# A change to a kernel

A Trainium2 kernel in raw Bass. Each change is traced through the code before it is run; then its result is given, and at the end why.

## The inputs

From the reference program:

~~~python
D_MODEL = 2048
BATCH = 1
SEQ = 256
DEPTH = 1
CTX_LEN = 256
GRID_W = 64
N_MIXERS = 3
MIXER_NA = 0
MIXER_GMLP = 1
MIXER_CONV = 2
NA_HEADS = 16
HEAD_DIM = D_MODEL // NA_HEADS
WIN_H = 8
WIN_W = 16
QROWS = 2
GM_WIDTH = 2 * D_MODEL
GM_GROUPS = 16
GM_GROUP_DIM = GM_WIDTH // GM_GROUPS
GM_CHUNK = 128
FFN_DIM = 5504
N_MOD = 6
EPS = 1e-6
H_A = 8
DQK_A = 128
DV_A = 256
D_A = H_A * DV_A
QK_A = H_A * DQK_A
CHUNK = 64
CONV_K = 4
H_B = 16
D_NOPE = 128
D_ROPE = 64
D_HQK = D_NOPE + D_ROPE
D_VB = 128
D_B = H_B * D_VB
Q_LORA = 512
KV_LORA = 512
Q_BLOCK = 128
ROPE_THETA = 10000.0
NEG_INF = -1e30
SPLIT_SIZES = (QK_A, QK_A, D_A, D_A, H_A, H_A, D_A, Q_LORA, KV_LORA, D_ROPE, D_B, D_MODEL, D_MODEL)
N_IN = sum(SPLIT_SIZES)
_drawn_inputs = setup_inputs
def setup_inputs(seed=0):
    out = dict(first_inputs(seed))
    for name, value in second_inputs(seed + 1).items():
        if name != "x":
            out[name + "_2"] = value
    return out
def setup_inputs(seed=0):
    import zlib
    import numpy as np
    out = dict(_drawn_inputs(seed))
    spreads = {}
    factors = {'norm_mix_g': 8.0,
     'b_ada': 2.739,
     'na_q_g': 8.0,
     'na_k_g': 8.0,
     'na_rpb': 8.0,
     'ffn_conv_b': 8.0,
     'norm_g_2': 8.0,
     'mlstm_norm_g_2': 8.0,
     'q_lat_g_2': 8.0,
     'kv_lat_g_2': 8.0,
     'q_norm_g_2': 8.0,
     'k_norm_g_2': 8.0}
    for name, (base, spread) in spreads.items():
        noise = np.random.default_rng([zlib.crc32(name.encode()), seed]).standard_normal(out[name].shape)
        drawn = base * np.exp(spread * noise) if base else spread * noise
        out[name] = __import__('jax').numpy.asarray(drawn.astype(out[name].dtype))
    for name, factor in factors.items():
        out[name] = (out[name] * factor).astype(out[name].dtype)
    return out
~~~

## The kernel

This version passes the check below. Parts that the changes do not touch are left out, as marked.

~~~python
import numpy as np
import concourse.bass as bass
import concourse.mybir as mybir
F32 = mybir.dt.float32
F32R = mybir.dt.float32r
I32 = mybir.dt.int32
ALU = mybir.AluOpType
ACT = mybir.ActivationFunctionType
AX = mybir.AxisListType.X
T = 256
D = 2048
KC = 16
# ... lines 13 to 15 left out
ADA_W = 1024
NRAW = 5
# ... lines 18 to 24 stand in the diff
    parts, rem = [], TWO_PI
    for bits in (5, 17):
# ... lines 27 to 40 left out
    def wait_ge(self, sem, val):
        if val > self.seen.get(id(sem), 0):
            self.seen[id(sem)] = val
            self.engine.wait_ge(sem, val)
class Chain:
    def __init__(self, sem):
        self.sem, self.n = sem, 0
    def up(self):
        self.n += 1
        return 1
# ... lines 51 to 66 left out
def products():
    out = []
    def add(name, g, w, segs, k0=0, nk=KC):
        out.append((name, g, k0, nk, mat_tiles(w, segs, k0, nk)))
# ... lines 71 to 93 left out
    for name, g in SECOND:
        if name in cols:
            add(name, g, "w_in", [(cols[name] + 512 * g, 512)])
        else:
# ... lines 98 to 106 stand in the diff
    return out
# ... lines 108 to 111 left out
class Program:
    def __init__(self):
# ... lines 114 to 131 left out
        up = rest[n_wo:n_wo + up0]
# ... lines 133 to 138 left out
        for at in (self.mat_at, self.ada_at, self.chunk_at):
# ... lines 140 to 143 left out
        self.landed, count, before = [], [0] * slots, [None] * slots
# ... lines 145 to 151 left out
        self.steps, self.at, m, self.tile0 = [], {}, 0, []
# ... lines 153 to 160 left out
        for p, (name, g, k0, nk, tiles) in enumerate(self.prods):
# ... lines 162 to 166 left out
            for t in tiles:
# ... lines 168 to 171 left out
                    k += 1
# ... lines 173 to 180 stand in the diff
        self.order, self.use = {}, {}
    def idle(self, name, n):
        for i in range(n):
            self.at[name, i, 0] = len(self.steps)
            self.steps.append(Step("idle", len(self.steps)))
# ... lines 186 to 191 left out
    def put(self, where, plus, job, key, phase, uses=0):
        self.side[self.at[where] + plus].append((job, key, phase, uses))
# ... lines 194 to 204 left out
def schedule():
    P = Program()
# ... lines 207 to 211 left out
        at = ("chunk", 8 * c + 7, 0)
        for phase in range(3):
            P.put(at, 0, "rows", c, phase)
        for ch in (2 * c, 2 * c + 1):
# ... lines 216 to 219 left out
        at = ("chunk", 8 * c + 10, 0) if c < NCH - 1 else ("early", NCH - 2, 0)
        P.put(at, 0, "split", 2 * c + 1, 0)
    at = ("early", NCH - 1, 0)
    P.put(at, 0, "split", KC, 0)
    for job, g in (("k_out", 0), ("k_out", 1), ("q_out", 0), ("q_out", 1)):
        P.put(at, 0, job, g, 0)
    for g in range(8):
        after = ("v", 1, 0) if g == 0 else ("q", g + 1, 0) if g < 7 else ("wo", 0, 0)
# ... lines 228 to 241 left out
        plus = ((3, 4, 5, 6, 8, 9, 17, 18, 20, 21), (23, 24, 25, 26, 27, 28, 35, 36, 38, 39))
# ... lines 243 to 248 left out
        for hh in range(2):
# ... lines 250 to 274 left out
        at = ("tail", 3 + c // 2, 0) if c < 10 else ("up", 0, c - 10)
# ... lines 276 to 278 left out
        nxt = ("down0", 0, 0) if g == 10 else ("down1", 0, 0) if g == 21 else ("up", g + 1, 0)
# ... lines 280 to 282 left out
        for phase, n in ((5, 6), (6, 8), (7, 10)):
# ... lines 284 to 289 left out
        at = ("tail2", 3 + c // 2, 0) if c < 10 else ("small", 0, c - 10)
# ... lines 291 to 299 left out
    for z, nxt in enumerate((("lat", 1, 0), ("mqk", 0, 0))):
# ... lines 301 to 305 left out
    for g in range(4):
        P.put(("mv", g, 0), 0, "m_conv", g, 0)
        for j in range(4):
            P.put(("mv", g, 0), 1 + j, "m_conv", g, 1 + j)
        P.put(("mv", g, 0), 6, "m_conv", g, 5)
# ... lines 311 to 322 stand in the diff
        if name in ("sig", "silu", "out"):
            P.put(nxt, 0, "gate", x, 0)
            P.put(nxt, 1, "gate", x, 1)
# ... lines 326 to 338 left out
        else:
# ... lines 340 to 345 left out
            base = P.at[nxt] + 9
            for hh in range(4):
                step = 9 if g < 3 else 8
# ... lines 349 to 377 stand in the diff
    base = 16512
    def at(name, shape, dt, kb):
        return nc.alloc_sbuf_tensor_at(name, shape, dt, offset=base + int(kb * KB))
    S = {n: nc.alloc_semaphore("s_" + n) for n in SEMS}
# ... lines 382 to 386 left out
    X = at("X", [128, KC, T], F32, 44)
# ... lines 388 to 391 left out
    def const(name, shape, dt=F32):
        n = int(np.prod(shape[1:])) * 4
        t = at(name, shape, dt, used[0])
        used[0] += ((n + 31) // 32 * 32) / KB
        assert used[0] <= 74, (name, used[0])
        return t
    ident = const("ident", [128, 128])
    ones = const("ones", [128, 128])
    means = const("means", [128, 7])
    sel = const("sel", [128, 2])
    m2048, m512, m256, m192, m128 = (means[:, n:n + 1] for n in range(5))
# ... lines 403 to 415 left out
    mg = const("mg", [128, KC])
# ... lines 417 to 420 left out
    gb = const("gb", [8, 2])
    aT = const("aT", [128, 2, 8])
    eT = const("eT", [128, 2, 8])
# ... lines 424 to 429 stand in the diff
    A1 = const("A1", [128, 2, KC])
# ... lines 431 to 433 left out
    XC = at("XC", [128, KC, T], F32, 140)
# ... lines 435 to 453 left out
    CA = [at(f"CA{i}", [128, 2, 512], F32, 154 + 4 * i) for i in range(2)]
# ... lines 455 to 476 stand in the diff
    SQR = at("SQR", [128, 2, T], F32, 195)
    RT = at("RT", [128, 2, T], F32, 197)
    posi = at("posi", [128, T], I32, 199)
# ... lines 480 to 493 stand in the diff
    def use(job, key, phase, more=0):
        return P.use[job, key, phase] + more
# ... lines 496 to 506 stand in the diff
        return g if name == "k" and g < 2 else P.of[name, g] + 1
    def out_sem(name, g):
        if name == "q" and g < 2:
            return S[f"side{g + 1}"]
        return S[f"out{turn(name, g) % 2}"]
    def out_done(name, g):
        return out_sem(name, g), turn(name, g) // 2 + 1
    def result(name, g):
        return PG[turn(name, g) % 2]
    def q_result(g):
        return PS[g + 1][:, :] if g < 2 else result("q", g)[:, 0, :]
    def product_done(name, g):
        if name in ("q", "k") and g < 2:
            n = (("k", 0), ("k", 1), ("q", 0), ("q", 1)).index((name, g))
            return (S["early"], n + 1) if n < 3 else (S["used"], KC)
        return S["used"], P.done(name, g)
# ... lines 523 to 527 left out
        return S["mod_lo"], nth("mod", (z, c), 1)
# ... lines 529 to 535 stand in the diff
    squares = sorted((n, x[1]) for x, n in P.order.items() if (x[0], x[2]) == ("square", 0))
    def flat(a):
        return a.rearrange("p a n -> p (a n)")
    def quad(a):
# ... lines 540 to 545 stand in the diff
        t = plan[i]
# ... lines 547 to 606 left out
    def gpsimd(po):
# ... lines 608 to 617 left out
        for h in range(16):
# ... lines 619 to 621 left out
            for half in range(2):
                src = bass.AP(pad_dram, (h * 15 + 5 - half) * 128, [[1, 64], [128, 6], [1, 64]])
# ... lines 624 to 629 left out
        po.dma_start(fcb[:, :], I["ffn_cb"]).then_inc(S["convw"], 16)
        for g in range(22):
            nb, _ = up_group(g)
            b, n = g % 2, T * nb
            w.wait_ge(S["gated_f"], g + 1)
# ... lines 635 to 640 stand in the diff
                             CSN[:, 0, :].unsqueeze(1).to_broadcast([128, 2, T]), ALU.mult).then_inc(S["lq_cos"], 1)
    def tensor(pe):
        w = Waits(pe)
        def chunk(n):
# ... lines 645 to 651 left out
            src = raw_of(i)
# ... lines 653 to 679 left out
        def operands(name, k):
# ... lines 681 to 695 left out
            if name in ("qr", "qn", "v", "kn", "v2"):
                z = name in ("v2", "kn")
# ... lines 698 to 710 stand in the diff
        def product(step):
            name, g, k0, nk, tiles = P.prods[step.p]
            t = turn(name, g)
            ps = PG[t % 2]
            if step.opens:
                w.wait_ge(S["lo"], step.m + 1)
            if step.first:
# ... lines 718 to 724 stand in the diff
                    dst, cols = ps[:, j // per, n * (j % per):n * (j % per) + n], slice(128 * j, 128 * j + 128)
                    pe.matmul(dst, xh[:, cols], hi, start=step.first and j % per == 0, stop=False, skip_group_check=True)
                    pe.matmul(dst, xl[:, cols], hi, start=False, stop=False, skip_group_check=True)
                    end = pe.matmul(dst, xh[:, cols], lo, start=False, stop=step.last, skip_group_check=True)
            else:
                n = xh.shape[1]
                per = 512 // n
                for j in range((hi.shape[1] + 127) // 128):
                    c0, c1 = 128 * j, min(128 * j + 128, hi.shape[1])
                    dst = ps[0:c1 - c0, j // per, n * (j % per):n * (j % per) + n]
# ... lines 735 to 739 left out
        def spread(u, n):
            w.wait_ge(*free(u))
            pe.matmul(bank(u)[:, 0:128 * n], ones[:, :], flat(DIAG[:, 0:n, :]), start=True, stop=True).then_inc(S["side"], 1)
        def piece(job, key, phase):
# ... lines 744 to 848 left out
            elif job == "mlstm":
                h, g = key, key // 2
                hh, b = h % 2, g % 2
                if phase == 0:
# ... lines 853 to 858 left out
                    w.wait_ge(S["m_qk"], g + 1)
                    w.wait_ge(*free(u + 1))
                    pe.matmul(bank(u + 1)[:, 0:256], k[:, 0:128], q, start=True, stop=False, skip_group_check=True)
                    pe.matmul(bank(u + 1)[:, 256:384], k[:, 128:256], q[:, 128:256], start=False, stop=True,
                              skip_group_check=True).then_inc(S["side"], 1)
# ... lines 864 to 896 stand in the diff
                pe.matmul(ps[:, :], rot[:, :], flat(LQR[key % 2][:, :, :]), start=True, stop=True).then_inc(S["side"], 1)
            elif (job, phase) in (("qn_out", 1), ("kn_out", 1)):
                k_side = job == "kn_out"
                w.wait_ge(S["kn_sq" if k_side else "qn_sq"], key + 1)
# ... lines 901 to 918 left out
            elif job == "mla":
                h, g = key, key // 4
                hh, b = h % 4, g % 2
                if phase == 0:
# ... lines 923 to 930 left out
                    pe.matmul(ps[:, 0:256], qr[:, 128:256], kr, start=False, stop=False, skip_group_check=True)
                    pe.matmul(ps[:, 256:384], qn[:, 0:128], kn[:, 0:128], start=False, stop=False, skip_group_check=True)
# ... lines 933 to 939 stand in the diff
                    end.then_inc(S["side"], 1)
                elif phase == 7:
# ... lines 942 to 952 stand in the diff
            elif step.kind == "early":
# ... lines 954 to 958 left out
    def scalar(ac):
# ... lines 960 to 972 left out
        def piece(job, key, phase):
# ... lines 974 to 1110 left out
                ac.activation(quad(LTMP[:, :, :]), result("lat", z)[:, :, :], ACT.Copy).then_inc(out_sem("lat", z), 1)
# ... lines 1112 to 1115 left out
            elif (job, phase) == ("m_conv", 0):
# ... lines 1117 to 1124 left out
                end.then_inc(S["m_centre"], 1)
            elif (job, phase) == ("m_conv", 5):
                w.wait_ge(*out_done("mqk", key))
                ac.activation(MQK[key % 2][:, :, :], MQK[key % 2][:, :, :], ACT.Silu).then_inc(S["m_qk"], 1)
            elif (job, phase) == ("mv_out", 0):
# ... lines 1130 to 1136 stand in the diff
                if h >= 1:
                    w.wait_ge(*emptied(use("mlstm", h - 1, 0, 1)))
                w.wait_ge(*emptied(use("small", 0, 3)))
                ac.activation(ME[:, 0:128], MA[:, 0, :], ACT.Exp, bias=aT[:, 0, h:h + 1])
                ac.activation(ME[:, 128:256], bank(u)[:, 128:256], ACT.Exp,
                              bias=aT[:, 0, h:h + 1]).then_inc(emptying(u), 1)
# ... lines 1143 to 1176 stand in the diff
                    w.wait_ge(*full(use("mla", 4 * g - 5, 0)))
                ac.activation(LQR[b][:, :, :], src, ACT.Copy, scale=gr[:, 0:1]).then_inc(out_sem("qr", g), 1)
# ... lines 1179 to 1197 left out
                ac.activation(LV[b][:, :, :], result("v2", g)[:, :, :], ACT.Copy).then_inc(out_sem("v2", g), 1)
            elif job == "mla":
# ... lines 1200 to 1202 left out
                if phase == 1:
                    u = use("mla", h, 0)
                    w.wait_ge(S["l_mask"], h + 1)
                    ac.activation(LS[:, 0, :], bank(u)[:, 0:128], ACT.Copy,
                                  scale=RQ[:, b, 2 * hh + 1:2 * hh + 2]).then_inc(emptying(u), 1)
                elif phase == 3:
                    w.wait_ge(S["l_max"], h + 1)
                    ac.activation(LSf[:, 0:256], LSf[:, 0:256], ACT.Exp, bias=s1[:, 8:9], accum_out=s1[:, 10:11])
                    ac.activation(LSf[:, 256:384], LSf[:, 256:384], ACT.Exp, bias=s1[:, 9:10],
                                  accum_out=s1[:, 11:12]).then_inc(S["l_exp"], 1)
                elif phase == 6:
                    u = use("mla", h, 5)
                    w.wait_ge(*full(u))
                    if h >= 1:
                        w.wait_ge(*full(use("mla", h - 1, 7)))
                    ac.activation(flat(LP[:, :, :]), bank(u)[:, 0:384], ACT.Copy).then_inc(emptying(u), 1)
# ... lines 1219 to 1241 stand in the diff
        ac.activation(CSP[:, :, 0:2], CS[:, :, :].rearrange("p z k -> p k z"), ACT.Silu).then_inc(S["silu_c"], 1)
        for s, step in enumerate(steps):
# ... lines 1244 to 1247 left out
    def vector(dv):
# ... lines 1249 to 1263 left out
                dv.tensor_scalar(acc[:, :], raw_of(i), CSs[:, 0, k:k + 1], None, ALU.mult).then_inc(S["ada_dv"], 1)
# ... lines 1265 to 1280 left out
        def rsqrt(src, n, eps, sem=None):
            v, y, a = CV[:, 0, 0:n], CV[:, 1, 0:n], CV[:, 2, 0:n]
            w.wait_ge(S["diag"], written[0])
            w.wait_ge(c.sem, c.n)
            if sem is None:
                dv.tensor_scalar(v, src, eps, 1.0e38, ALU.add, ALU.min).then_inc(c.sem, c.up())
                w.wait_ge(c.sem, c.n)
            else:
                dv.tensor_scalar(v, src, eps, 1.0e38, ALU.add, ALU.min).then_inc(sem[0], 1)
                w.wait_ge(*sem)
            dv.tensor_scalar(y.bitcast(I32), v.bitcast(I32), -0.5, 1597463007.0, ALU.mult,
                             ALU.add).then_inc(c.sem, c.up())
            for _ in range(3):
                w.wait_ge(c.sem, c.n)
                dv.scalar_tensor_tensor(out=a, in0=y, scalar=-0.5, in1=y, op0=ALU.mult,
                                        op1=ALU.mult).then_inc(c.sem, c.up())
                w.wait_ge(c.sem, c.n)
                dv.tensor_tensor(a, a, v, ALU.mult).then_inc(c.sem, c.up())
                w.wait_ge(c.sem, c.n)
                dv.scalar_tensor_tensor(out=y, in0=a, scalar=1.5, in1=y, op0=ALU.add,
                                        op1=ALU.mult).then_inc(c.sem, c.up())
            w.wait_ge(c.sem, c.n)
            return y
        def diag(job, key, cols, n):
            d = written[0]
            assert diag_nth(job, key) == d + 1, (job, key)
            if d:
                w.wait_ge(*full(spreads[d - 1][0]))
            w.wait_ge(*const_done)
            dv.tensor_tensor(DIAG[:, 0:n, :], ident[:, :].unsqueeze(1).to_broadcast([128, n, 128]),
                             cols.unsqueeze(2).to_broadcast([128, n, 128]), ALU.mult).then_inc(S["diag"], 1)
            written[0] += 1
        def piece(job, key, phase):
# ... lines 1314 to 1482 left out
                    end.then_inc(out_sem("up", g), 1)
# ... lines 1484 to 1586 left out
            elif job == "mlstm":
# ... lines 1588 to 1596 left out
                elif phase == 3:
                    u = use("mlstm", h, 0, 1)
                    w.wait_ge(*full(u))
                    w.wait_ge(S["m_e"], h + 1)
                    if h >= 1:
                        w.wait_ge(*full(use("mlstm", h - 1, 4, 1)))
# ... lines 1603 to 1614 stand in the diff
                    w.wait_ge(*emptied(use("small", 0, 3)))
                    dv.tensor_tensor(dcol[:, 2:4], dcol[:, 2:4], eT[:, :, h], ALU.max).then_inc(c.sem, c.up())
# ... lines 1617 to 1638 stand in the diff
                dst = OB if name == "out" else HA
                w.wait_ge(*out_done(name, g))
# ... lines 1641 to 1651 stand in the diff
                if key >= 1:
                    w.wait_ge(S["lqr"], key)
                dv.tensor_tensor(RT[:, :, :], two(bank(u)[:, :]), CSN[:, 1, :].unsqueeze(1).to_broadcast([128, 2, T]),
                                 ALU.mult).then_inc(emptying(u), 1)
# ... lines 1656 to 1690 left out
            elif job == "mla":
# ... lines 1692 to 1705 left out
                elif phase == 2:
                    w.wait_ge(S["l_mask"], h + 1)
                    w.wait_ge(*emptied(use("mla", h, 0)))
                    if h >= 1:
                        w.wait_ge(S["l_exp"], h)
                    dv.tensor_reduce(s1[:, 8:9], LSf[:, 0:256], AX, ALU.max, negate=True)
# ... lines 1712 to 1743 stand in the diff
                w.wait_ge(*product_done("wb", g))
# ... lines 1745 to 1760 stand in the diff
                for j in range(2):
# ... lines 1762 to 1842 left out
~~~

## The check

Each version is built for the chip and then run in the instruction-level simulator with its race detector on. The run must end, and the outputs must be finite and agree with the reference within bounds. A version can fail by a data race, a semaphore race, a deadlock, NaN or inf, wrong values, a read of memory that it has not written, or a refusal by the build. The simulator fills memory that was never written with NaN and refuses most reads of bytes that still belong to an earlier tile.

## Change 1, to the kernel above

~~~diff
--- before.py
+++ after.py
@@ -18,7 +18,8 @@
 FIRST = (156, 160, 164, 168, 186, 195, 199, 203)
 NCH = 8
 NSPL = 3
-NB = 3
+NB = 4
+TOKENS = ("v", "v2", "mv", "sig", "silu", "out", "mix", "mixb", "wa", "wb")
 TWO_PI = 2 * np.pi
 MAGIC = 12582912.0
 def turn_parts():
@@ -98,9 +99,9 @@
             w, per, c0, n = parts[name]
             add(name, g, w, [(per * h + c0, n) for h in range(4 * g, 4 * g + 4)], 0, 4)
     for g in range(4):
+        add("mixb", g, "w_in", [(13392 + 512 * g, 512)])
+    for g in range(4):
         add("wa", g, "w_a", [(512 * g, 512)])
-    for g in range(4):
-        add("mixb", g, "w_in", [(13392 + 512 * g, 512)])
     for name in ("wb", "wout"):
         for g in range(4):
             add(name, g, "w_b" if name == "wb" else "w_out", [(512 * g, 512)])
@@ -173,8 +174,6 @@
                 m += 1
             if (name, g) in (("wo", 3), ("down1", 3)):
                 self.idle("tail" if name == "wo" else "tail2", 12)
-            if (name, g) == ("mixb", 3):
-                self.idle("wpre", 4)
             if (name, g) == ("wout", 3):
                 self.idle("end", 2)
         self.side = [[] for _ in self.steps]
@@ -311,12 +310,12 @@
         after = ("mqk", g + 1, 0) if g < 3 else ("sig", 0, 0)
         P.put(after, 0, "mv_out", g, 0)
         for hh in range(2):
-            for phase, n in enumerate((1, 2, 3, 4, 6, 7, 9, 10, 12, 13)):
-                uses = (2, 0, 0, 0, 2, 0, 1, 0, 1, 0)[phase]
+            for phase, n in enumerate((1, 2, 3, 4, 6, 7, 9, 11)):
+                uses = (2, 0, 0, 0, 2, 0, 0, 0)[phase]
                 P.put(after, 16 * hh + n, "mlstm", 2 * g + hh, phase, uses)
     seq = list(SECOND)
     after = {x: seq[i + 1] for i, x in enumerate(seq[:-1])}
-    after[seq[-1]] = ("wa", 0)
+    after[seq[-1]] = ("mixb", 0)
     for x in seq:
         name, g = x
         nxt = (*after[x], 0)
@@ -349,29 +348,34 @@
                 for phase, n in enumerate((0, 1, 2, 3, 4, 5, 6, 7, 8)):
                     uses = (1, 0, 0, 0, 0, 1, 0, 1, 0)[phase]
                     P.side[base + step * hh + n].append(("mla", 4 * g + hh, phase, uses))
+    def turned(name, g, at, plus):
+        P.put(at, plus, "turned", (name, g), 0, 1)
+        P.put(at, plus + 1, "turned", (name, g), 1)
     for i in range(8):
-        P.put(("out", 3, 2 * i), 0, "split_ha", i, 0)
+        turned("ha", i, ("mix", 3, 0), min(2 * i, 14))
     for g in range(4):
-        P.put(("wa", g + 1, 0) if g < 3 else ("mixb", 0, 0), 0, "wa_out", g, 0)
-        P.put(("mixb", g + 1, 0) if g < 3 else ("wpre", 0, 0), 0, "mix", ("mixb", g), 0)
+        P.put(("mixb", g + 1, 0) if g < 3 else ("wa", 0, 0), 0, "mix", ("mixb", g), 0)
+    for i in range(8):
+        turned("ob", i, ("wa", 0, 0), min(2 * i + 1, 14))
+    for g in range(4):
+        P.put(("wa", g + 1, 0) if g < 3 else ("wb", 0, 0), 0, "wa_out", g, 0)
+    for g in range(4):
         nxt = ("wb", g + 1, 0) if g < 3 else ("wout", 0, 0)
         P.put(nxt, 0, "wb_out", g, 0)
         for i in range(2):
-            P.put(nxt, 1 + i, "split_y", 2 * g + i, 0)
+            turned("y", 2 * g + i, nxt, 2 + 2 * i)
         P.put(("wout", g + 1, 0) if g < 3 else ("end", 0, 0), 0, "out", g, 0)
-    for i in range(8):
-        P.put(("wpre", 1, 0) if i < 2 else ("wb", 0, i - 2), 0, "split_ob", i, 0)
     P.count()
     return P
 SEMS = ("energy", "energy_sq", "rx", "early", "ada_sel", "cond", "const", "xload", "cload", "pad", "bias0", "bias1", "convw", "pos", "stored", "silu_c", "hi", "lo", "used",
-        "ada_pe", "ada_dv", "ada_row", "side", "side0", "side1", "side2", "out0", "out1",
+        "ada_pe", "ada_dv", "ada_row", "side", "side0", "side1", "side2", "side3", "out0", "out1",
         "dve", "act", "pool", "squared", "diag", "mod_t", "mod_hi", "mod_lo", "gain", "scales", "maxed", "exped", "weighed",
         "o_hi", "biased", "masked", "l_mask", "q_sq", "k_sq", "rq",
         "centre", "gated_f", "glu", "h_hi", "h_lo",
         "rope", "kr_sq", "kr_raw", "kr_rot", "gate_a", "gate_b", "gate_d", "lat_sq", "lat_hi",
-        "lat_lo", "m_centre", "m_qk", "m_a", "m_e", "m_sq", "qr_sq", "lq_cos", "lqr",
-        "qn_sq", "kn_sq", "l_max", "l_exp", "l_p", "gated", "ha_hi", "ha_lo", "ob_hi", "ob_lo",
-        "y_part", "y", "y_hi", "y_lo", "xo")
+        "lat_lo", "m_centre", "m_qk", "m_a", "m_e", "m_den", "m_sq", "m_r", "qr_sq", "lq_cos", "lqr",
+        "qn_sq", "kn_sq", "l_max", "l_exp", "l_sum", "gated", "ha_hi", "ob_hi",
+        "mv_ones", "y_part", "y", "y_hi", "xo")
 def build(nc, I, out):
     P = schedule()
     plan, steps = P.plan, P.steps
@@ -424,6 +428,9 @@
     s1 = const("s1", [128, 16])
     RQ = const("RQ", [128, 2, 8])
     dcol = const("dcol", [128, 6])
+    msum = const("msum", [128, 2])
+    mr = const("mr", [128, 4])
+    lsum = const("lsum", [128, 4])
     CV = const("CV", [128, 3, 8])
     ssum = const("ssum", [128, 2])
     CSs = const("CSs", [128, 2, KC])
@@ -455,22 +462,21 @@
     CE = [at(f"CE{i}", [128, 512], F32, 162 + 2 * i) for i in range(2)]
     HHL = at("HHL", [128, 2, KC, T], F32R, 76)
     LAT = at("LAT", [128, 2, 2, 4, T], F32R, 108)
-    HA = at("HA", [128, KC, T], F32, 124)
-    OB = at("OB", [128, KC, T], F32, 140)
-    MQK = [at(f"MQK{i}", [128, 4, T], F32, 156 + 8 * i) for i in range(2)]
-    MV = [at(f"MV{i}", [128, 2, 512], F32, 160 + 8 * i) for i in range(2)]
+    HA = at("HA", [128, 2, D], F32, 124)
+    OB = at("OB", [128, 2, D], F32, 140)
+    MQK = [at(f"MQK{i}", [128, 4, T], F32, 156 + 4 * i) for i in range(2)]
+    MV = [at(f"MV{i}", [128, 2, 2, T + 1], F32, 164 + 5 * i) for i in range(2)]
     LQN = [at(f"LQN{i}", [128, 4, T], F32, 156 + 16 * i) for i in range(2)]
     LKN = [at(f"LKN{i}", [128, 4, T], F32, 160 + 16 * i) for i in range(2)]
     LV = [at(f"LV{i}", [128, 2, 512], F32, 164 + 16 * i) for i in range(2)]
     LQR = [at(f"LQR{i}", [128, 2, T], F32, 168 + 16 * i) for i in range(2)]
     LKR = [at(f"LKR{i}", [128, 2, T], F32, 170 + 16 * i) for i in range(2)]
-    LTMP = at("LTMP", [128, 4, T], F32, 172)
-    LSQ = at("LSQ", [128, 4, T], F32, 176)
+    LTMP = at("LTMP", [128, 4, T], F32, 174)
+    LSQ = at("LSQ", [128, 4, T], F32, 192)
     MA = at("MA", [128, 2, 128], F32, 185)
     ME = at("ME", [128, 384], F32, 186)
     MP = at("MP", [128, 384], F32, 188)
-    MSQ = at("MSQ", [128, 512], F32, 191)
-    MN = at("MN", [128, 2, T], F32, 197)
+    MSQ = at("MSQ", [128, 2, T], F32, 189.5)
     LS = at("LS", [128, 3, 128], F32, 188)
     LP = at("LP", [128, 3, 128], F32, 189.5)
     SQN = at("SQN", [128, 4, T], F32, 191)
@@ -480,14 +486,14 @@
     ang, whole, turned = (at(f"ang{i}", [128, T], F32, 187 + i) for i in range(3))
     KRT = at("KRT", [128, 2, T], F32, 201)
     CSN = at("CSN", [128, 2, T], F32, 203)
-    RG = [at(f"RG{i}", [128, 4, T], F32, 60 + 4 * i) for i in range(2)]
+    RG = [at(f"RG{i}", [128, 2, 512], F32, 60 + 4 * i) for i in range(2)]
     VHL = at("VHL", [128, 2, KC, T], F32R, 156)
     WHL = at("WHL", [128, 2, KC, T], F32R, 76)
-    GA = at("GA", [128, KC, T], F32, 108)
-    GB = at("GB", [128, KC, T], F32, 124)
+    GA = at("GA", [128, 2, D], F32, 108)
+    GB = at("GB", [128, 2, D], F32, 124)
     PG = [nc.alloc_psum_tensor(f"PG{i}", [128, 2, 512], F32) for i in range(2)]
     PS = [nc.alloc_psum_tensor(f"PS{i}", [128, 512], F32) for i in range(NB)]
-    PX = nc.alloc_psum_tensor("PX", [128, 512], F32)
+    PX = PS[3]
     pad_dram = nc.dram_tensor("pad_rpb", [16 * 15 * 128 + 256], F32)
     def bank(u):
         return PS[u % NB]
@@ -496,11 +502,11 @@
     def emptying(u):
         return S[f"side{u % NB}"]
     def free(u):
-        return emptying(u), u // NB + 1
+        return emptying(u), u // NB + (u % NB < 3)
     def full(u):
         return S["side"], u + 1
     def emptied(u):
-        return emptying(u), u // NB + 2
+        return emptying(u), u // NB + 1 + (u % NB < 3)
     def nth(job, key, phase):
         return P.order[job, key, phase] + 1
     def turn(name, g):
@@ -529,7 +535,7 @@
     def mods_done(col):
         return emptied(use("ada_red", (col - 2 * D) // ADA_W, 0))
     spreads = sorted((u, x) for x, u in P.use.items()
-                     if (x[0], x[2]) in (("norm", 1), ("k_mul", 0), ("lat", 3), ("mlstm", 8), ("kn_mul", 0)))
+                     if (x[0], x[2]) in (("norm", 1), ("k_mul", 0), ("lat", 3), ("kn_mul", 0)))
     def diag_nth(job, key):
         job = {"k": "k_mul", "kn": "kn_mul"}.get(job, job)
         return [x[:2] for _, x in spreads].index((job, key)) + 1
@@ -540,6 +546,9 @@
         return a.rearrange("p (a c) n -> p a (c n)", a=2)
     def two(a):
         return a.rearrange("p (a n) -> p a n", a=2)
+    def cols4(a, g):
+        return a[:, :, 512 * g:512 * g + 512]
+    turns = {"ha": (HA, VHL, "ha", mg), "ob": (OB, WHL, "ob", None), "y": (GA, VHL, "y", None)}
     def rev(tile, off, dims):
         return bass.AP(tile, off + 63, dims + [[-1, 64]])
     def raw_of(i):
@@ -635,6 +644,8 @@
             po.tensor_tensor(CE[b][:, 0:n], CE[b][:, 0:n], CA[b][:, 1, 0:n], ALU.mult).then_inc(S["glu"], 1)
         w.wait_ge(*product_done("down1", 3))
         po.dma_start(posi[:, :], I["positions"].partition_broadcast(128)).then_inc(S["pos"], 16)
+        for b in range(2):
+            po.memset(MV[b][:, :, :, T:T + 1], 1.0).then_inc(S["mv_ones"], 1)
         for g in range(4):
             w.wait_ge(*full(use("qr_out", g, 1)))
             po.tensor_tensor(LQR[g % 2][:, :, :], LQR[g % 2][:, :, :],
@@ -698,13 +709,13 @@
                 w.wait_ge(S["lat_lo"], 4 * z + k + 1)
                 return LAT[:, int(z), 0, k, :], LAT[:, int(z), 1, k, :]
             if name == "wa":
-                w.wait_ge(S["ha_lo"], k // 2 + 1)
+                w.wait_ge(*emptied(use("turned", ("ha", k // 2), 0)))
                 return VHL[:, 0, k, :], VHL[:, 1, k, :]
             if name == "wb":
-                w.wait_ge(S["ob_lo"], k // 2 + 1)
+                w.wait_ge(*emptied(use("turned", ("ob", k // 2), 0)))
                 return WHL[:, 0, k, :], WHL[:, 1, k, :]
             if name == "wout":
-                w.wait_ge(S["y_lo"], k // 2 + 1)
+                w.wait_ge(*emptied(use("turned", ("y", k // 2), 0)))
                 return VHL[:, 0, k, :], VHL[:, 1, k, :]
             w.wait_ge(*mod_done("h", k))
             return HHL[:, 0, k, :], HHL[:, 1, k, :]
@@ -718,7 +729,7 @@
                 w.wait_ge(S[f"out{t % 2}"], t // 2)
             xh, xl = operands(name, step.k)
             hi, lo = weights(step)
-            if name in ("v", "v2", "mv"):
+            if name in TOKENS:
                 n = hi.shape[1]
                 per = 512 // n
                 for j in range(xh.shape[1] // 128):
@@ -864,33 +875,30 @@
                 elif phase == 4:
                     w.wait_ge(*emptied(use("mlstm", h, 0, 1)))
                     w.wait_ge(*out_done("mv", g))
+                    w.wait_ge(S["mv_ones"], 2)
                     w.wait_ge(*free(u))
-                    for eh in range(2):
-                        c = 256 * hh + 128 * eh
-                        pe.matmul(ps[:, T * eh:T * eh + T], MV[b][:, 0, c:c + 128], MP[:, 0:256], start=eh == 0,
-                                  stop=False, skip_group_check=True)
-                        end = pe.matmul(ps[:, T * eh + 128:T * eh + T], MV[b][:, 1, c:c + 128], MP[:, 256:384],
-                                        start=False, stop=eh == 1, skip_group_check=True)
-                    end.then_inc(S["side"], 1)
+                    pe.matmul(ps[:, 0:T + 1], MP[:, 0:128], MV[b][:, 0, hh, :], start=True,
+                              stop=True).then_inc(S["side"], 1)
                     w.wait_ge(*free(u + 1))
-                    pe.matmul(bank(u + 1)[:, 0:1], MP[:, 0:128], ones[:, 0:1], start=True, stop=False,
-                              skip_group_check=True)
-                    pe.matmul(bank(u + 1)[:, 1:2], MP[:, 128:256], ones[:, 0:1], start=False, stop=False,
-                              skip_group_check=True)
-                    pe.matmul(bank(u + 1)[:, 1:2], MP[:, 256:384], ones[:, 0:1], start=False, stop=True,
-                              skip_group_check=True).then_inc(S["side"], 1)
-                elif phase == 6:
-                    w.wait_ge(S["m_sq"], h + 1)
-                    w.wait_ge(*free(u))
+                    pe.matmul(bank(u + 1)[:, 0:T + 1], MP[:, 128:256], MV[b][:, 0, hh, :], start=True, stop=False)
+                    pe.matmul(bank(u + 1)[:, 0:T + 1], MP[:, 256:384], MV[b][:, 1, hh, :], start=False,
+                              stop=True).then_inc(S["side"], 1)
+            elif (job, phase) == ("turned", 0):
+                name, i = key
+                src = turns[name][0]
+                if name == "ha":
+                    w.wait_ge(S["gated"], P.order["gate", ("silu", i // 2), 1] + 1)
+                elif name == "ob":
+                    w.wait_ge(S["gated"], P.order["gate", ("out", i // 2), 1] + 1)
+                else:
+                    w.wait_ge(S["y"], 2 * (i // 2) + 2)
+                w.wait_ge(*free(u))
+                for ch in range(2):
                     for n in range(2):
-                        for eh in range(2):
-                            c = T * eh + 128 * n
-                            end = pe.matmul(ps[:, n:n + 1], MSQ[:, c:c + 128], m256, start=n == 0 and eh == 0,
-                                            stop=n == 1 and eh == 1, skip_group_check=True)
-                    end.then_inc(S["side"], 1)
-                elif phase == 8:
-                    w.wait_ge(S["diag"], diag_nth("mlstm", key))
-                    spread(u, 2)
+                        c0 = 128 * (2 * i + ch)
+                        end = pe.transpose(ps[:, T * ch + 128 * n:T * ch + 128 * n + 128], src[:, n, c0:c0 + 128],
+                                           ident[:, :])
+                end.then_inc(S["side"], 1)
             elif (job, phase) == ("qr_out", 1):
                 w.wait_ge(*out_done("qr", key))
                 w.wait_ge(*free(u))
@@ -933,7 +941,7 @@
                     pe.matmul(ps[:, 256:384], qr[:, 0:128], kr[:, 0:128], start=False, stop=True,
                               skip_group_check=True).then_inc(S["side"], 1)
                 elif phase == 5:
-                    w.wait_ge(S["l_p"], h + 1)
+                    w.wait_ge(S["l_exp"], h + 1)
                     w.wait_ge(*free(u))
                     for n, blk in enumerate((2, 0, 1)):
                         end = pe.transpose(ps[:, 128 * n:128 * n + 128], LS[:, blk, :], ident[:, :])
@@ -942,11 +950,11 @@
                     w.wait_ge(*emptied(use("mla", h, 5)))
                     w.wait_ge(*out_done("v2", g))
                     w.wait_ge(*free(u))
-                    LPf = flat(LP[:, :, :])
-                    pe.matmul(ps[:, 0:256], LV[b][:, 0, 128 * hh:128 * hh + 128], LPf[:, 0:256], start=True, stop=False,
-                              skip_group_check=True)
-                    pe.matmul(ps[:, 128:256], LV[b][:, 1, 128 * hh:128 * hh + 128], LPf[:, 256:384], start=False,
-                              stop=True, skip_group_check=True).then_inc(S["side"], 1)
+                    v = LV[b][:, :, 128 * hh:128 * hh + 128]
+                    pe.matmul(ps[:, 0:128], LP[:, 0, :], v[:, 0, :], start=True, stop=False, skip_group_check=True)
+                    pe.matmul(ps[:, 128:256], LP[:, 1, :], v[:, 0, :], start=False, stop=False, skip_group_check=True)
+                    pe.matmul(ps[:, 128:256], LP[:, 2, :], v[:, 1, :], start=False, stop=True,
+                              skip_group_check=True).then_inc(S["side"], 1)
         for s, step in enumerate(steps):
             if step.kind == "chunk":
                 chunk(step.n)
@@ -1130,7 +1138,8 @@
                 w.wait_ge(*product_done("mv", key))
                 if key >= 2:
                     w.wait_ge(*full(use("mlstm", 2 * key - 3, 4, 1)))
-                ac.activation(MV[key % 2][:, :, :], result("mv", key)[:, :, :], ACT.Copy).then_inc(out_sem("mv", key), 1)
+                ac.activation(MV[key % 2][:, :, :, 0:T], result("mv", key)[:, :, :].rearrange("p j (h e) -> p j h e", h=2),
+                              ACT.Copy).then_inc(out_sem("mv", key), 1)
             elif (job, phase) == ("mlstm", 2):
                 h, u = key, use("mlstm", key, 0)
                 w.wait_ge(S["m_a"], h + 1)
@@ -1143,34 +1152,38 @@
                 ac.activation(ME[:, 256:384], MA[:, 1, :], ACT.Exp, bias=aT[:, 1, h:h + 1]).then_inc(S["m_e"], 1)
             elif (job, phase) == ("mlstm", 5):
                 h, u = key, use("mlstm", key, 4)
-                w.wait_ge(*full(u))
-                if h >= 1:
-                    w.wait_ge(*full(use("mlstm", h - 1, 6)))
-                ac.activation(MSQ[:, :], bank(u)[:, :], ACT.Square).then_inc(S["m_sq"], 1)
-                if h >= 1:
-                    w.wait_ge(*emptied(use("mlstm", h - 1, 8)))
-                ac.activation(MN[:, :, :], two(bank(u)[:, :]), ACT.Copy).then_inc(emptying(u), 1)
+                w.wait_ge(S["m_den"], h + 1)
+                for n in range(2):
+                    end = ac.activation(MSQ[:, n, :], bank(u + n)[:, 0:T], ACT.Square, accum_out=msum[:, n:n + 1])
+                end.then_inc(S["m_sq"], 1)
+            elif (job, phase) == ("mlstm", 7):
+                h, u = key, use("mlstm", key, 4)
+                w.wait_ge(S["m_r"], h + 1)
+                for n in range(2):
+                    c0 = 2 * (h % 2) + n
+                    ac.activation(HA[:, n, T * h:T * h + T], bank(u + n)[:, 0:T], ACT.Copy,
+                                  scale=mr[:, c0:c0 + 1]).then_inc(emptying(u + n), 1)
             elif (job, phase) == ("gate", 0):
                 name, g = key
                 n = P.order[job, key, 0]
                 w.wait_ge(*product_done(name, g))
                 if n >= 2:
                     w.wait_ge(S["gated"], n - 1)
-                ac.activation(quad(RG[n % 2][:, :, :]), result(name, g)[:, :, :],
+                ac.activation(RG[n % 2][:, :, :], result(name, g)[:, :, :],
                               ACT.Sigmoid if name == "sig" else ACT.Silu).then_inc(out_sem(name, g), 1)
             elif (job, phase) == ("mix", 0):
                 name, g = key
                 w.wait_ge(*product_done(name, g))
                 if name == "mixb":
-                    w.wait_ge(S["ha_lo"], 8)
-                ac.activation(quad((GA if name == "mix" else GB)[:, 4 * g:4 * g + 4, :]), result(name, g)[:, :, :],
+                    w.wait_ge(*full(use("turned", ("ha", 7), 0)))
+                ac.activation(cols4(GA if name == "mix" else GB, g), result(name, g)[:, :, :],
                               ACT.Sigmoid).then_inc(out_sem(name, g), 1)
             elif (job, phase) == ("qr_out", 0):
                 g, b = key, key % 2
                 w.wait_ge(*product_done("qr", g))
                 if g >= 1:
                     w.wait_ge(*full(use("qn_out", g - 1, 1)))
-                w.wait_ge(*emptied(use("mlstm", 7, 8)))
+                w.wait_ge(*emptied(use("mlstm", 7, 4, 1)))
                 src = two(result("qr", g)[:, 0, :])
                 ac.activation(SQR[:, :, :], src, ACT.Square).then_inc(S["qr_sq"], 1)
                 if g >= 2:
@@ -1219,23 +1232,29 @@
                 elif phase == 8:
                     u = use("mla", h, 7)
                     w.wait_ge(*full(u))
-                    ac.activation(OB[:, h, :], bank(u)[:, 0:256], ACT.Copy).then_inc(emptying(u), 1)
-            elif job == "split_ha":
-                if key == 0:
+                    w.wait_ge(S["l_sum"], h + 1)
+                    for n in range(2):
+                        c0 = 2 * (h % 2) + 1 - n
+                        end = ac.activation(OB[:, n, 128 * h:128 * h + 128], bank(u)[:, 128 * n:128 * n + 128], ACT.Copy,
+                                            scale=lsum[:, c0:c0 + 1])
+                    end.then_inc(emptying(u), 1)
+            elif (job, phase) == ("turned", 1):
+                (name, i), u = key, use("turned", key, 0)
+                dst, gain = turns[name][1], turns[name][3]
+                if name == "ha":
                     w.wait_ge(*emptied(use("mla", 15, 7)))
-                w.wait_ge(S["gated"], P.order["gate", ("silu", key // 2), 1] + 1)
-                ac.activation(VHL[:, 0, 2 * key:2 * key + 2, :], HA[:, 2 * key:2 * key + 2, :],
-                              ACT.Copy).then_inc(S["ha_hi"], 1)
-            elif job == "split_ob":
-                w.wait_ge(S["gated"], P.order["gate", ("out", key // 2), 1] + 1)
-                w.wait_ge(*product_done("mixb", 3))
-                ac.activation(WHL[:, 0, 2 * key:2 * key + 2, :], OB[:, 2 * key:2 * key + 2, :],
-                              ACT.Copy).then_inc(S["ob_hi"], 1)
-            elif job == "split_y":
-                w.wait_ge(*product_done("wa", 3))
-                w.wait_ge(S["y"], key + 1)
-                ac.activation(VHL[:, 0, 2 * key:2 * key + 2, :], GA[:, 2 * key:2 * key + 2, :],
-                              ACT.Copy).then_inc(S["y_hi"], 1)
+                elif name == "ob":
+                    w.wait_ge(*product_done("mixb", 3))
+                else:
+                    w.wait_ge(*product_done("wa", 3))
+                w.wait_ge(*full(u))
+                if gain is None:
+                    end = ac.activation(dst[:, 0, 2 * i:2 * i + 2, :], two(bank(u)[:, :]), ACT.Copy)
+                else:
+                    for ch in range(2):
+                        end = ac.activation(dst[:, 0, 2 * i + ch, :], bank(u)[:, T * ch:T * ch + T], ACT.Copy,
+                                            scale=gain[:, 2 * i + ch:2 * i + ch + 1])
+                end.then_inc(S[name + "_hi"], 1)
         w.wait_ge(S["cond"], 16)
         ac.activation(CSs[:, :, :], CS[:, :, :], ACT.Silu).then_inc(S["silu_c"], 1)
         w.wait_ge(S["pool"], 1)
@@ -1603,12 +1622,14 @@
                     dv.scalar_tensor_tensor(out=MP[:, :], in0=bank(u)[:, 0:384], scalar=128.0 ** -0.5, in1=ME[:, :],
                                             op0=ALU.mult, op1=ALU.mult).then_inc(emptying(u), 1)
                 elif phase == 5:
-                    u = use("mlstm", h, 4, 1)
-                    w.wait_ge(*full(u))
-                    if h >= 1:
-                        w.wait_ge(c.sem, c.n)
-                    dv.tensor_copy(dcol[:, 0:2], bank(u)[:, 0:2]).then_inc(emptying(u), 1)
-                    w.wait_ge(*emptied(u))
+                    u = use("mlstm", h, 4)
+                    w.wait_ge(c.sem, c.n)
+                    for n in range(2):
+                        w.wait_ge(*full(u + n))
+                        end = dv.tensor_copy(dcol[:, n:n + 1], bank(u + n)[:, T:T + 1])
+                    end.then_inc(S["m_den"], 1)
+                elif phase == 6:
+                    w.wait_ge(S["m_den"], h + 1)
                     dv.scalar_tensor_tensor(out=dcol[:, 2:4], in0=dcol[:, 0:2], scalar=-1.0, in1=dcol[:, 0:2],
                                             op0=ALU.mult, op1=ALU.max).then_inc(c.sem, c.up())
                     w.wait_ge(c.sem, c.n)
@@ -1617,22 +1638,15 @@
                     w.wait_ge(c.sem, c.n)
                     dv.scalar_tensor_tensor(out=dcol[:, 4:6], in0=dcol[:, 2:4], scalar=EPS, in1=dcol[:, 2:4],
                                             op0=ALU.mult, op1=ALU.mult).then_inc(c.sem, c.up())
-                elif phase == 7:
-                    u = use("mlstm", h, 6)
-                    w.wait_ge(*full(u))
                     w.wait_ge(c.sem, c.n)
-                    dv.tensor_tensor(dcol[:, 4:6], bank(u)[:, 0:2], dcol[:, 4:6], ALU.add).then_inc(emptying(u), 1)
-                    w.wait_ge(*emptied(u))
-                    diag("mlstm", h, rsqrt(dcol[:, 4:6], 2, 0.0), 2)
-                elif phase == 9:
-                    u = use("mlstm", h, 8)
-                    w.wait_ge(*full(u))
-                    w.wait_ge(*emptied(use("mlstm", h, 4)))
-                    for eh in range(2):
-                        ch = 2 * h + eh
-                        end = dv.scalar_tensor_tensor(out=HA[:, ch, :], in0=MN[:, eh, :], scalar=mg[:, ch:ch + 1],
-                                                      in1=bank(u)[:, 0:T], op0=ALU.mult, op1=ALU.mult)
-                    end.then_inc(emptying(u), 1)
+                    w.wait_ge(S["m_sq"], h + 1)
+                    dv.scalar_tensor_tensor(out=dcol[:, 4:6], in0=msum[:, :], scalar=1.0 / T, in1=dcol[:, 4:6],
+                                            op0=ALU.mult, op1=ALU.add).then_inc(c.sem, c.up())
+                    y = rsqrt(dcol[:, 4:6], 2, 0.0)
+                    if h >= 2:
+                        w.wait_ge(*emptied(use("mlstm", h - 2, 4, 1)))
+                    c0 = 2 * (h % 2)
+                    dv.tensor_copy(mr[:, c0:c0 + 2], y).then_inc(S["m_r"], 1)
             elif (job, phase) == ("gate", 1):
                 name, g = key
                 n = P.order[job, key, 1]
@@ -1641,11 +1655,10 @@
                 if name == "out":
                     w.wait_ge(*emptied(use("mla", 4 * g + 3, 7)))
                 elif name == "sig":
-                    w.wait_ge(*emptied(use("mlstm", 2 * g + 1, 8)))
+                    w.wait_ge(*emptied(use("mlstm", 2 * g + 1, 4, 1)))
                 else:
                     w.wait_ge(S["gated"], P.order["gate", ("sig", g), 1] + 1)
-                dv.tensor_tensor(dst[:, 4 * g:4 * g + 4, :], dst[:, 4 * g:4 * g + 4, :], RG[n % 2][:, :, :],
-                                 ALU.mult).then_inc(S["gated"], 1)
+                dv.tensor_tensor(cols4(dst, g), cols4(dst, g), RG[n % 2][:, :, :], ALU.mult).then_inc(S["gated"], 1)
             elif (job, phase) == ("qr_out", 2):
                 u = use("qr_out", key, 1)
                 w.wait_ge(*full(u))
@@ -1712,32 +1725,30 @@
                     dv.tensor_reduce(s1[:, 9:10], LSf[:, 256:384], AX, ALU.max, negate=True).then_inc(S["l_max"], 1)
                 elif phase == 4:
                     w.wait_ge(S["l_exp"], h + 1)
-                    if h >= 1:
-                        w.wait_ge(S["l_p"], h)
-                    dv.reciprocal(s1[:, 12:14], s1[:, 10:12]).then_inc(c.sem, c.up())
-                    w.wait_ge(c.sem, c.n)
-                    dv.tensor_scalar(LSf[:, 0:256], LSf[:, 0:256], s1[:, 12:13], None, ALU.mult)
-                    dv.tensor_scalar(LSf[:, 256:384], LSf[:, 256:384], s1[:, 13:14], None,
-                                     ALU.mult).then_inc(S["l_p"], 1)
-            elif job == "split_ha":
-                w.wait_ge(S["ha_hi"], key + 1)
-                dv.tensor_tensor(VHL[:, 1, 2 * key:2 * key + 2, :], HA[:, 2 * key:2 * key + 2, :],
-                                 VHL[:, 0, 2 * key:2 * key + 2, :], ALU.subtract).then_inc(S["ha_lo"], 1)
-            elif job == "split_ob":
-                w.wait_ge(S["ob_hi"], key + 1)
-                dv.tensor_tensor(WHL[:, 1, 2 * key:2 * key + 2, :], OB[:, 2 * key:2 * key + 2, :],
-                                 WHL[:, 0, 2 * key:2 * key + 2, :], ALU.subtract).then_inc(S["ob_lo"], 1)
-            elif job == "split_y":
-                w.wait_ge(S["y_hi"], key + 1)
-                dv.tensor_tensor(VHL[:, 1, 2 * key:2 * key + 2, :], GA[:, 2 * key:2 * key + 2, :],
-                                 VHL[:, 0, 2 * key:2 * key + 2, :], ALU.subtract).then_inc(S["y_lo"], 1)
+                    if h >= 2:
+                        w.wait_ge(*emptied(use("mla", h - 2, 7)))
+                    c0 = 2 * (h % 2)
+                    dv.reciprocal(lsum[:, c0:c0 + 2], s1[:, 10:12]).then_inc(S["l_sum"], 1)
+            elif (job, phase) == ("turned", 1):
+                (name, i), u = key, use("turned", key, 0)
+                _, dst, _, gain = turns[name]
+                w.wait_ge(S[name + "_hi"], i + 1)
+                for ch in range(2):
+                    k, src = 2 * i + ch, bank(u)[:, T * ch:T * ch + T]
+                    if gain is not None:
+                        end = dv.scalar_tensor_tensor(out=dst[:, 1, k, :], in0=src, scalar=gain[:, k:k + 1],
+                                                      in1=dst[:, 0, k, :], op0=ALU.mult, op1=ALU.subtract)
+                if gain is None:
+                    end = dv.tensor_tensor(dst[:, 1, 2 * i:2 * i + 2, :], two(bank(u)[:, :]), dst[:, 0, 2 * i:2 * i + 2, :],
+                                           ALU.subtract)
+                end.then_inc(emptying(u), 1)
             elif job == "wa_out":
                 g = key
                 w.wait_ge(*product_done("wa", g))
                 w.wait_ge(*out_done("mix", g))
                 for j in range(2):
-                    ch = 4 * g + 2 * j
-                    end = dv.tensor_tensor(GA[:, ch:ch + 2, :], two(result("wa", g)[:, j, :]), GA[:, ch:ch + 2, :], ALU.mult)
+                    ga = GA[:, j, 512 * g:512 * g + 512]
+                    end = dv.tensor_tensor(ga, result("wa", g)[:, j, :], ga, ALU.mult)
                 end.then_inc(out_sem("wa", g), 1)
             elif job == "wb_out":
                 g = key
@@ -1745,16 +1756,15 @@
                 w.wait_ge(*out_done("mixb", g))
                 w.wait_ge(*out_done("wa", g))
                 for j in range(2):
-                    ch = 4 * g + 2 * j
-                    end = dv.tensor_tensor(GB[:, ch:ch + 2, :], two(result("wb", g)[:, j, :]), GB[:, ch:ch + 2, :], ALU.mult)
+                    ga, gb_ = (x[:, j, 512 * g:512 * g + 512] for x in (GA, GB))
+                    end = dv.tensor_tensor(gb_, result("wb", g)[:, j, :], gb_, ALU.mult)
                     if j == 0:
                         end.then_inc(S["y_part"], 1)
                         w.wait_ge(S["y_part"], g + 1)
                     else:
                         end.then_inc(out_sem("wb", g), 1)
                         w.wait_ge(*out_done("wb", g))
-                    dv.tensor_tensor(GA[:, ch:ch + 2, :], GB[:, ch:ch + 2, :], GA[:, ch:ch + 2, :],
-                                     ALU.add).then_inc(S["y"], 1)
+                    dv.tensor_tensor(ga, gb_, ga, ALU.add).then_inc(S["y"], 1)
             elif job == "out":
                 g = key
                 w.wait_ge(*product_done("wout", g))
~~~

### Trace

1. The hunks in order.
- Constants: `NB` 3→4, `TOKENS` added.
- Products: `mixb` moves before `wa`; the `wpre` idle goes.
- Schedule: `mlstm` shrinks to 8 phases with uses (2,0,0,0,2,0,0,0); `turned` (1 use) replaces `split_ha/ob/y`.
- Semaphores: `side3`, `m_den`, `m_r`, `l_sum`, `mv_ones` come; `l_p`, `ha_lo`, `ob_lo`, `y_lo` go.
- Buffers: `msum`, `mr`, `lsum` are new; HA, OB, GA, GB, RG become token-major; MQK, MV, LTMP, LSQ, MSQ move; MN goes; `PX = PS[3]`.
- `free`/`emptied` counts, `spreads`, `cols4`, `turns`.
- Pool memsets the ones column of MV.
- PE, ACT and DVE bodies of `mlstm`, `mla`, `turned`, `gate`, `mix`, `wa_out`, `wb_out`.

2. PSUM space. PG takes 2 × 2 banks and PS takes 4 × 1, so 8. PX formerly had the eighth bank. The total stays 8 banks of 2 KiB per partition, the number the Trainium skill gives.

3. Counts of `free`. Bank 0: u=0 needs 1, u=4 needs 2. Bank 3: u=3 needs 3//4+0=0, u=7 needs 1. Banks 0..2 keep an initial extra release, as the old `u // NB + 1` had; `side3` is new and starts at 0. `emptied(3)` is 1 and `emptied(7)` is 2. These agree with one release per use. u=3 itself waits on nothing explicit; whether the earlier PX reader is ordered before it rests on left-out lines (545–679, 744–848). That stays open.

4. mLSTM releases. Phase 0 takes u, u+1, phase 4 takes u+2, u+3. Phase 4 releases now come only from phase 7: `.then_inc(emptying(u + n), 1)` for n=0,1. The removed releases (dcol copy, MN copy, phases 7 and 9) are gone with their uses. Head 0: phase 4 at n=6, phase 7 at n=11, next head's phase 0 at n=17. Head 7 ends at 16+11=27 steps after `sig 0`, within `sig 1`. No circular wait.

5. mLSTM values. The old form used MP[:,0:256] as key block 0 against both query blocks and MP[:,256:384] as key block 1 against query block 1. The new `MP[:, 0:128]` as lhsT gives query block 0; 128:256 plus 256:384 with MV block 1 give query block 1. Output is 257 fp32 columns, 1028 B, inside a bank. The second bank's group is start=True, then start=False on the same columns. Column T is the denominator through ones. The norm uses sum(num²)/256 + EPS·den², then rsqrt: the earlier m256 mean and dcol sum.

6. Does ACT collide with DVE in that bank? DVE copies column T after `full(u + n)` and raises `m_den`; ACT squares after `w.wait_ge(S["m_den"], h + 1)`. Phase 7 waits `m_r`. `msum` for h+1 is written after `m_den` h+2, which DVE reaches behind `w.wait_ge(c.sem, c.n)`, after reading the old msum. `mr` alternates by h%2, with a wait on h-2's release. The reuse is covered.

7. MV addresses. One MV is 2·2·257·4 = 4112 B: 164..168.016 and 169..173.016 KiB. MQK ends at 164, LTMP starts at 174. The 16 bytes at 168 meet LQR0, whose writer now waits `emptied(use("mlstm", 7, 4, 1))`. Who writes column T first? Pool memset, after `product_done("down1", 3)`; ACT writes only 0:T, and PE waits `mv_ones` 2. Thus no NaN from the ones column. CE1 at 164..166 is last used by DVE's `up_out` phase 7 of g=21, which precedes the end of down1. Lines 435–453 may hold another tenant of 164..173 during `tail2`; the printed lines do not decide it.

8. Other moves. MSQ is 189.5..191.5: `turned` angle data at 189..190 precede it and MP already reused that zone; LP and SQN come after the qr wait. LSQ is 192..196, crossing SQN and SQR (195..197). SQN/SQR writers of the qr stage come after mLSTM. Whether the rotary key part of `small` squares into SQR near LSQ is in left-out lines. PE order through `lat` 0 would cover PE readers, but the other readers are not shown.

9. MLA. Scores hold query block 1 in columns 0:256 and block 0 in 256:384. Transposes in order (2,0,1) make LP0 = block 0, LP1 and LP2 = block 1 with keys 0 and 1. The new matmuls match. The first start=True clears the bank's bits, the second overwrites columns 128:256, the third adds, as the Trainium skill describes for has_written. Reciprocals: lsum[c0] is block 1, lsum[c0+1] block 0; ACT uses `2 * (h % 2) + 1 - n`, correct. The removed `l_p` is replaced by `l_exp` for PE and `l_sum` for ACT; lsum reuse waits on `emptied(use("mla", h - 2, 7))`. s1[10:12] is overwritten only after `l_max` of the next head, which DVE raises later than its reciprocal.

10. Token-major products. xh is [128,256], so j=0,1; n=512, per=1, each j filling one bank of PG with its own start. RG [128,2,512] matches. Gate g covers columns 512g..: heads 2g, 2g+1 for HA and 4g..4g+3 for OB; the waits name the last head of each.

11. `turned`. ha: i=0 at step 0, i=7 at 14/15 of `mix 3`. It waits the silu gate, which comes after sig. Four [128,128] transposes fill 512 columns; the layout matches `T * ch + 128 * n`. ACT writes hi, DVE waits `S[name + "_hi"]`, subtracts, and releases; PE operands wait that release. `mg` is applied per channel k after the gates; multiplication commutes. DVE's STT has one PSUM input only.

12. Overlaps at the end. GB (124..140) over HA: ACT waits full of turned ha 7. WHL (76..108) over HHL: `product_done("mixb", 3)`, now earlier than `wa`. VHL for y: `product_done("wa", 3)`. OB is not touched by GB. y: `2 * (i // 2) + 2` equals two increments per g; y6 and y7 run at `wout 0` steps 2..5, needed first at k=12 and 14. No deadlock.

13. Constants grow by 96 bytes against the 74 KiB assertion; the total cannot be formed from printed lines. The `diag` assertion loses mlstm from both `spreads` and its callers together.

14. Every printed access has a closing line. The riskiest new access is PE writing bank 3 at u=3 with a wait of 0; nothing printed shows it broken, and the author's count treats it separately. Second are the MV memset and LSQ placements. For the visible risk of ones read before written, `w.wait_ge(S["mv_ones"], 2)` closes it. The forecast is a pass, with a data race as the main alternative.

Verdict before the run: it passes the check (chance of passing: 70 in 100).

### Result

The version passed the check. It also gave the right result on a Trainium2 chip.

## Why change 1 passed

A near version failed with a data race:

~~~text
RaceCondition: Single-core race (core 0)
WRITE(LTMP_170) without proper synchronization with prior op WRITE(MV1_159) which is Pool instruction #84, but this WRITE is only synchronized with Pool instructions through #81.
Prior Instruction I-26858 :  PL Memset out=[dt.float32@MV1_159_set+256:[[1028, 128], [257, 4]]] mode=Const constant=1065353216  update:S[s_mv_ones]++1
Current Instruction I-20380 : ACT Activation out=[dt.float32@LTMP_170_set:[[1024, 128], [1, 1024]]] in=[dt.float32@PG1_set:[[1024, 128], [1, 1024]], 0, 1, 0] func=ActivationFunctionType.Copy  update:S[s_out1]++1
~~~

From that version to this one:

~~~diff
--- before.py
+++ after.py
@@ -472,10 +472,10 @@
     LQR = [at(f"LQR{i}", [128, 2, T], F32, 168 + 16 * i) for i in range(2)]
     LKR = [at(f"LKR{i}", [128, 2, T], F32, 170 + 16 * i) for i in range(2)]
-    LTMP = at("LTMP", [128, 4, T], F32, 172)
-    LSQ = at("LSQ", [128, 4, T], F32, 176)
+    LTMP = at("LTMP", [128, 4, T], F32, 174)
+    LSQ = at("LSQ", [128, 4, T], F32, 192)
     MA = at("MA", [128, 2, 128], F32, 185)
     ME = at("ME", [128, 384], F32, 186)
     MP = at("MP", [128, 384], F32, 188)
-    MSQ = at("MSQ", [128, T], F32, 191)
+    MSQ = at("MSQ", [128, 2, T], F32, 189.5)
     LS = at("LS", [128, 3, 128], F32, 188)
     LP = at("LP", [128, 3, 128], F32, 189.5)
@@ -1155,5 +1155,5 @@
                 w.wait_ge(S["m_den"], h + 1)
                 for n in range(2):
-                    end = ac.activation(MSQ[:, :], bank(u + n)[:, 0:T], ACT.Square, accum_out=msum[:, n:n + 1])
+                    end = ac.activation(MSQ[:, n, :], bank(u + n)[:, 0:T], ACT.Square, accum_out=msum[:, n:n + 1])
                 end.then_inc(S["m_sq"], 1)
             elif (job, phase) == ("mlstm", 7):
@@ -1235,5 +1235,5 @@
                     w.wait_ge(S["l_sum"], h + 1)
                     for n in range(2):
-                        c0 = 2 * (h % 2) + n
+                        c0 = 2 * (h % 2) + 1 - n
                         end = ac.activation(OB[:, n, 128 * h:128 * h + 128], bank(u)[:, 128 * n:128 * n + 128], ACT.Copy,
                                             scale=lsum[:, c0:c0 + 1])
~~~

The place most easily broken is the new Pool memset `po.memset(MV[b][:, :, :, T:T + 1], 1.0)`. It waits for `product_done("down1", 3)`, but only PE waits on `S["mv_ones"]`. No printed ACT line does, so ACT's latent copy into `LTMP` can run beside the memset. Only separate bytes keep them apart.

`MV1` takes 2·2·257·4 = 4112 bytes, from 169 to about 173.016 KiB. Its ones sit at byte offsets 1024, 2052, 3080 and 4108.

In the near version `LTMP` started at 172 KiB. The last two ones, near 172.008 and 173.012 KiB, lay inside it. The message names this pair: the Pool memset of `MV1_159` and the ACT Copy into `LTMP_170`, which was synchronized with Pool only through #81 while the memset is #84.

In this version `LTMP = at("LTMP", [128, 4, T], F32, 174)` covers 174 to 178 KiB, clear of `MV1`. `LSQ` leaves 176 for 192, since it would now meet `LTMP`. The kernel before the change had no memset of `MV`.

The deciding rule comes from the message: overlapping writes by two engines need a synchronization between them. The Trainium skill likewise calls engines independent processors unless a semaphore orders them. The chip run gave the right result.

The trace in hindsight. Step 7 decided it: `MV1` ends at 173.016 KiB and "LTMP starts at 174". It did not ask whether ACT's latent copy waits for the memset; `mv_ones`, cited in step 14, is awaited by PE only.

Step 4 is wrong that the releases of the `dcol` and `MN` copies "are gone with their uses": phase 4 keeps its two uses, and phase 7 now releases them. Step 8 overstates in "MP already reused that zone": of the angle data's 189 to 190 KiB, `MP` (188 to 189.5 KiB) reuses only the first half and stops where `MSQ` begins. Step 14 is false in "Every printed access has a closing line": the printed lines give bank 3's first use a wait of 0, which step 3 leaves open.

Steps 3, 7 and 8 rested on left-out lines, as did step 4's "within `sig 1`". The pass settles the doubts about bank 3, earlier tenants of 164 to 173 KiB and `LSQ` for this schedule.

To carry over. When a tile grows and a second engine starts writing part of it early, recount its end in bytes and compare it with each neighbour whose writer does not wait for that engine; a semaphore awaited only by the reader does not protect a neighbour whose writer waits on nothing that follows that reader's wait.
